# A change to a kernel

A Trainium2 kernel in raw Bass. Each change is traced through the code before it is run; then its result is given, and at the end why.

## The inputs

From the reference program:

~~~python
D_MODEL = 1024
BATCH = 1
SEQ = 512
DEPTH = 2
CHUNK = 64
Q_BLOCK = 128
ATT_HEADS = 8
ATT_HEAD_DIM = 64
ATT_WIDTH = ATT_HEADS * ATT_HEAD_DIM
IDX_HEADS = 8
IDX_HEAD_DIM = 64
TOPK_MAX = 256
POOL_GROUPS = 4
POOL_GROUP_DIM = 64
POOL_WIDTH = POOL_GROUPS * POOL_GROUP_DIM
POOL_WINDOWS = (2, 4, 8, 16)
CONV_WIDTH = 256
CONV_KERNEL = 31
MIX_WIDTH = ATT_WIDTH + POOL_WIDTH + CONV_WIDTH
IN_SIZES = (ATT_WIDTH, ATT_WIDTH, ATT_WIDTH,
            IDX_HEADS * IDX_HEAD_DIM, IDX_HEAD_DIM, IDX_HEADS,
            POOL_WIDTH,
            2 * CONV_WIDTH)
N_IN = sum(IN_SIZES)
N_GROUPS = 4
EXPERTS_PER_GROUP = 4
EXPERT_HIDDEN = 512
TOP_K_EXPERTS = 2
EPS = 1e-6
kernel_name = "hybrid_dsa_pool_conformer_hiermoe"
_drawn_inputs = setup_inputs
def setup_inputs(seed: int = 0) -> dict:
    key = jax.random.key(seed)
    ks = jax.random.split(key, 24)
    f32 = jnp.float32
    n = lambda k, shape: jax.random.normal(k, shape, f32)
    L, D, G, E, H = DEPTH, D_MODEL, N_GROUPS, EXPERTS_PER_GROUP, EXPERT_HIDDEN
    return {
        "x": n(ks[0], (BATCH, SEQ, D)),
        "norm1_g": 1.0 + 0.02 * n(ks[1], (L, D)),
        "w_in": n(ks[2], (L, D, N_IN)) * D ** -0.5,
        "pool_w": n(ks[3], (L, POOL_GROUPS, POOL_GROUP_DIM, POOL_GROUP_DIM)) * POOL_GROUP_DIM ** -0.5,
        "pool_scale": 1.0 + 0.02 * n(ks[4], (L, POOL_WIDTH)),
        "dw_w": n(ks[5], (L, CONV_KERNEL, CONV_WIDTH)) * CONV_KERNEL ** -0.5,
        "dw_b": 0.02 * n(ks[6], (L, CONV_WIDTH)),
        "conv_ln_g": 1.0 + 0.02 * n(ks[7], (L, CONV_WIDTH)),
        "conv_ln_b": 0.02 * n(ks[8], (L, CONV_WIDTH)),
        "pw_w": n(ks[9], (L, CONV_WIDTH, CONV_WIDTH)) * CONV_WIDTH ** -0.5,
        "pw_b": 0.02 * n(ks[10], (L, CONV_WIDTH)),
        "w_out": n(ks[11], (L, MIX_WIDTH, D)) * MIX_WIDTH ** -0.5,
        "norm2_g": 1.0 + 0.02 * n(ks[12], (L, D)),
        "rg_w": n(ks[13], (L, D, G)) * D ** -0.5,
        "rg_b": 0.01 * n(ks[14], (L, G)),
        "re_w": n(ks[15], (L, D, G * E)) * D ** -0.5,
        "re_b": 0.01 * n(ks[16], (L, G * E)),
        "w_gate": n(ks[17], (L, G, E, D, H)) * D ** -0.5,
        "w_up": n(ks[18], (L, G, E, D, H)) * D ** -0.5,
        "w_down": n(ks[19], (L, G, E, H, D)) * H ** -0.5,
        "final_g": 1.0 + 0.02 * n(ks[20], (D,)),
    }
def setup_inputs(seed=0):
    import zlib
    import numpy as np
    out = dict(_drawn_inputs(seed))
    spreads = {}
    factors = {'re_b': 2.879, 'final_g': 2.957}
    for name, (base, spread) in spreads.items():
        noise = np.random.default_rng([zlib.crc32(name.encode()), seed]).standard_normal(out[name].shape)
        drawn = base * np.exp(spread * noise) if base else spread * noise
        out[name] = __import__('jax').numpy.asarray(drawn.astype(out[name].dtype))
    for name, factor in factors.items():
        out[name] = (out[name] * factor).astype(out[name].dtype)
    return out
~~~

## The kernel

This version passes the check below. Parts that the changes do not touch are left out, as marked.

~~~python
from contextlib import ExitStack
import numpy as np
import concourse.bass as bass
from concourse import mybir
F32 = mybir.dt.float32
F32R = mybir.dt.float32r
I32 = mybir.dt.int32
ALU = mybir.AluOpType
ACT = mybir.ActivationFunctionType
AX = mybir.AxisListType.X
P = 128
D = 1024
SEQ = 512
DEPTH = 2
TT = SEQ // P
# ... lines 16 to 18 left out
TOPK = min(256, SEQ // 4)
ROUNDS = TOPK // 8
CW = 256
TAPS = 31
NG, NE, TOPE = 4, 4, 2
E = NG * NE
HID = 512
EPS = 1e-6
ATT_SCALE = float(HD) ** -0.5
IDX_SCALE = float(HD) ** -0.5 * float(HEADS) ** -0.5
NEG_INADM, NEG_TAKEN, NEG_TEST = -3.0e38, -3.4e38, -3.3e38
MASKED = -1.0e30
G_CONV, G_QI, G_KI, G_K, G_Q, G_V = range(6)
GROUPS = [(2376, 512), (1536, 512), (2048, 328), (512, 512), (0, 512), (1024, 512)]
PIECES_GROUP = 4
PIECES_IN = PIECES_GROUP * len(GROUPS)
PIECES_MIX = PIECES_IN + 8
# ... lines 36 to 42 stand in the diff
TILES = E + EXTRA
KEYS = [P * (b + 1) for b in range(TT)]
SC_AT = [None, 0, 256, 640]
SCORES = 1152
UNITS = TT * HEADS
VECS = TAPS + 5
V_DWB, V_LNG, V_LNB, V_PWB, V_PSC = range(TAPS, TAPS + 5)
C_ID, C_TRI, C_ONE, C_IOTA = 0, 128, 256, 384
C_REV, C_TOK, C_PW, C_PH = 512, 516, 520, 522
C_N = C_PH + 32
A_HROW = 0
A_QT, A_KT = 0, 2048
A_V = 4096
A_KI = 6144
A_P = A_KI
A_HPAD = 7168
A_ACC = A_HPAD + 2 * 542
# ... lines 60 to 69 left out
def trunk(nc, t, out):
    with ExitStack() as ctx:
        def sb(name, shape, dt=F32):
            return ctx.enter_context(nc.sbuf_tensor(name, shape, dt))
        def sem(name):
            return ctx.enter_context(nc.semaphore(name))
        arena = sb("arena", [P, A_N])
        x = sb("x_sb", [P, TT, D])
        a_hi = sb("a_hi", [P, DC, SEQ], F32R)
        a_lo = sb("a_lo", [P, DC, SEQ], F32R)
# ... lines 80 to 90 left out
        chan = sb("chan", [P, DEPTH, 2, VECS])
# ... lines 92 to 99 left out
        ovx = sb("ovx", [P, EXTRA + 1], I32)
        gates = sb("gates", [P, TOPE, TT])
        ps = ctx.enter_context(nc.psum_tensor("ps", [P, 8, 512], F32))
        h2d = [nc.dram_tensor(f"h2_rows{l}", (SEQ, D), F32, kind="Internal").ap() for l in range(DEPTH)]
        yd = nc.dram_tensor("y_rows", (TILES * P, D), F32, kind="Internal").ap()
        def ar(at, n, *dims):
            v = arena[:, at:at + n]
            if len(dims) == 2:
                return v.rearrange("p (a n) -> p a n", a=dims[0])
            return v
        hrow = ar(A_HROW, 4096, TT, D)
        qT, kT = ar(A_QT, 2048, 4, SEQ), ar(A_KT, 2048, 4, SEQ)
        qiT, v_sb = ar(A_V, 2048, 4, SEQ), ar(A_V, 2048, 4, SEQ)
        kiT, wT = ar(A_KI, 512), ar(A_KI + 512, 512)
        hpad = ar(A_HPAD, 1084, 2, 542)
        acc = ar(A_ACC, 1024, 2, SEQ)
        sq = ar(A_SQ, 1024, 2, SEQ)
        u = ar(A_U, 1056, 2, 528)
        ut = ar(A_UT, 1056, 2, 528)
        mask = [arena[:, A_MB0:A_MB0 + P]] + [arena[:, A_SC + SC_AT[b]:A_SC + SC_AT[b] + KEYS[b]] for b in range(1, TT)]
        lsb = ar(A_L, 1024, 2, 512)
# ... lines 121 to 126 stand in the diff
        slu, act = ar(A_V + 1024, HID), ar(A_V + 1536, HID)
        ysb = ar(A_Y, D)
        yc = [ar(at, D) for at in (A_HROW + 2 * D, A_HROW + 3 * D, A_P, A_ACC, A_SQ, A_V, A_V + D, A_PT)]
        squares = ar(A_L, D)
        lgT = ar(A_P, SEQ)
        slot_hot = ar(A_P, TT * TOPE * P, TT * TOPE, P)
        ident = cst[:, C_ID:C_ID + P]
        ones = cst[:, C_ONE:C_ONE + P]
        tri = cst[:, C_TRI:C_TRI + P]
        side = [acc, sq, hpad[:, :, 30:542], u[:, :, 16:528], ut[:, :, 16:528], pT] + [
            hrow[:, tt, :].rearrange("p (a n) -> p a n", a=2) for tt in range(TT)] + [
            ar(A_P, 1024, 2, 512), ar(A_SC, 1024, 2, 512)]
        SIDE_MIX, SIDE_ROWS = 6, 10
        at = A_SC
        R = {}
        for name, dims in (("lg", (TT, 20)), ("gd", (TT, 4)), ("ge", (TT, 4)), ("ei", (TT, 4)), ("t4", (TT, 4)), ("og", (TT, 4)),
# ... lines 143 to 146 left out
                           ("c2", (TOPE, TT)), ("d2", (TOPE, TT)), ("ex", (E,)), ("cum", (E,)), ("base", (E,)), ("oe", (EXTRA,)),
# ... lines 148 to 154 left out
            R[name] = view
            at += n
        R["cmp"] = R["tb"].rearrange("p a b c -> p (a b c)")[:, 0:EXTRA * E].rearrange("p (j e) -> p j e", j=EXTRA)
        assert at <= A_SC + SCORES, at
        head = sb("head", [P, 2, 16])[:]
        cst_in, chan_in, rout_in, pbd_in, x_in, pads, warmed = sem("cst_in"), sem("chan_in"), sem("rout_in"), sem("pbd_in"), [sem(f"x_in{tt}") for tt in range(TT)], sem("pads"), sem("warmed")
        chan_t, chan_set, rw_split = sem("chan_t"), sem("chan_set"), sem("rw_split")
        dve_step = sem("dve_step")
        raw_in = [sem(f"raw_in{s}") for s in range(RAW)]
        side_in = [sem(f"side_in{s}") for s in range(0, RING_E - RAW, SHARE)]
        w_hi_set, w_lo_set, w_used = sem("w_hi_set"), sem("w_lo_set"), sem("w_used")
        gain_in, ssq_set, ms_set, rms_set, hrow_set = (sem(n) for n in ("gain_in", "ssq_set", "ms_set", "rms_set", "hrow_set"))
        ht_ready, ht_hi, ht_lo = sem("ht_ready"), sem("ht_hi"), sem("ht_lo")
        proj_ready = sem("proj_ready")
        qi_set, ki_set, u_set, sig_set, glu_set, k_set, q_set, v_set = (
# ... lines 170 to 176 stand in the diff
            sem(n) for n in ("pool_ready", "mean_ready", "ln_d", "ln_sq", "var_ready", "ln_ms", "ln_rms", "ln_n", "ln_y", "pw_ready"))
        o_hi_set, o_lo_set, pw_hi, pw_lo, pool_hi, pool_lo = (
            sem(n) for n in ("o_hi_set", "o_lo_set", "pw_hi", "pw_lo", "pool_hi", "pool_lo"))
        out_ready, x_mixed = sem("out_ready"), sem("x_mixed")
        rlog_ready, lgt_set, rtok_ready, exp_in, exp_out, route_set, pos_ready, hot_set, tab_ready, tab_set, ovx_set = (
            sem(n) for n in ("rlog_ready", "lgt_set", "rtok_ready", "exp_in", "exp_out", "route_set", "pos_ready", "hot_set",
                             "tab_ready", "tab_set", "ovx_set"))
        y_zero = sem("y_zero")
        h2_stored = sem("h2_stored")
        yc_in = [sem(f"yc_in{tt}") for tt in range(TT)]
        x_moe, out_done = sem("x_moe"), sem("out_done")
        class Tiles:
            def __init__(self, tag, own_ring):
                self.xg_in = sem(f"xg_in{tag}")
                self.xt_ready = sem(f"xt_ready{tag}")
                self.xt_hi = sem(f"xt_hi{tag}")
                self.xt_lo = sem(f"xt_lo{tag}")
                self.silu_set = sem(f"silu_set{tag}")
                self.act_set = sem(f"act_set{tag}")
                self.at_ready = sem(f"at_ready{tag}")
                self.at_hi = sem(f"at_hi{tag}")
                self.at_lo = sem(f"at_lo{tag}")
                self.y_set_a = sem(f"y_set_a{tag}")
                self.y_set_v = sem(f"y_set_v{tag}")
                self.y_stored = sem(f"y_stored{tag}")
                if own_ring:
                    self.raw_in = [sem(f"raw_in{s}{tag}") for s in range(SPL)]
                    self.w_hi_set, self.w_lo_set, self.w_used = sem(f"w_hi_set{tag}"), sem(f"w_lo_set{tag}"), sem(f"w_used{tag}")
# ... lines 205 to 210 left out
        slot_of, turn, before = [], [], []
# ... lines 212 to 218 left out
        def place(S, i, n, w=1024):
# ... lines 220 to 226 left out
        def landed(S, i, n):
# ... lines 228 to 233 left out
            return side_in[(slot_of[m] - RAW) // SHARE], cnt(i, 32 * SHARE, 32 * SHARE * (turn[m] - back))
        def load(sp, S, i, n, sources, w=1024):
# ... lines 236 to 244 left out
            for a, src in enumerate(sources):
                sp.dma_start(dst[:, a, :], src).then_inc(landed(S, i, n)[0], 16)
# ... lines 247 to 259 left out
        def hi(eng, S, i, n, w=1024):
# ... lines 261 to 263 left out
            nc.scalar.activation(split_slot(w_hi, n, w), place(S, i, n, w), ACT.Copy).then_inc(S.w_hi_set, 1)
        def lo(eng, S, i, n, w=1024):
# ... lines 266 to 282 left out
        def _(sp):
            for tt in range(TT):
                sp.dma_start(x[:, tt, :], t["x"][0, tt * P:(tt + 1) * P, :]).then_inc(x_in[tt], 16)
            for l in range(DEPTH):
# ... lines 287 to 305 left out
                if l == 0:
                    sp.wait_ge(y_zero, 16 * EXTRA)
# ... lines 308 to 329 left out
                extra = sp.value_load(ovx[0:1, EXTRA:EXTRA + 1], min_val=0, max_val=EXTRA)
                with sp.If(extra > 0):
                    sp.wait_ge(main.w_lo_set, n)
                    for j in range(EXTRA):
# ... lines 334 to 338 left out
                    sp.wait_ge(over[l].w_lo_set, EXTRA * PIECES_E)
# ... lines 340 to 344 left out
        def _(pool):
            g = nc.gpsimd
            g.memset(warm[:], 1.0).then_inc(pads, 1)
            def gain_load(k):
                src = t["final_g"] if k == 2 * DEPTH else t["norm2_g" if k % 2 else "norm1_g"][k // 2]
                pool.dma_start(gain[:], src.partition_broadcast(P)).then_inc(gain_in, 16)
            gain_load(0)
            pool.dma_start(cst[:], t["shape_constants"]).then_inc(cst_in, 16)
            pool.dma_start(vrows[0:TAPS], t["dw_w"].rearrange("l k c -> k l c")).then_inc(chan_in, 16)
            for row, name in ((V_DWB, "dw_b"), (V_LNG, "conv_ln_g"), (V_LNB, "conv_ln_b"), (V_PWB, "pw_b"), (V_PSC, "pool_scale")):
                pool.dma_start(vrows[row:row + 1], t[name].unsqueeze(0)).then_inc(chan_in, 16)
            for v in (hpad[:, :, 0:30], u[:, :, 0:16], ut[:, :, 0:16], pbd[:], acc):
                g.memset(v, 0.0).then_inc(pads, 1)
            g.memset(mask[0], 0.0).then_inc(pads, 1)
            pool.wait_ge(pads, 7)
            g.memset(arena[0:CHUNK, A_MB0 + CHUNK:A_MB0 + P], MASKED).then_inc(pads, 1)
            pool.dma_start(rb[:, :, 0:NG], t["rg_b"].partition_broadcast(P)).then_inc(rout_in, 16)
            pool.dma_start(rb[:, :, NG:20], t["re_b"].partition_broadcast(P)).then_inc(rout_in, 16)
            for l in range(DEPTH):
                pool.dma_start(rw[:, l, :, 0:NG], t["rg_w"][l].rearrange("(c p) n -> p c n", p=P),
                               allow_slow_non_contiguous=True).then_inc(rout_in, 16)
                pool.dma_start(rw[:, l, :, NG:20], t["re_w"][l].rearrange("(c p) n -> p c n", p=P),
                               allow_slow_non_contiguous=True).then_inc(rout_in, 16)
                for h in range(2):
                    pool.dma_start(pbd[h * 64:(h + 1) * 64, l, :, h * 64:(h + 1) * 64],
                                   t["pool_w"][l, h::2].rearrange("g c d -> c g d")).then_inc(pbd_in, 16)
            for j in range(EXTRA):
                pool.dma_start(yd[(E + j) * P:(E + j + 1) * P, :], acc.rearrange("p a n -> p (a n)")).then_inc(y_zero, 16)
            for l in range(DEPTH):
# ... lines 374 to 379 stand in the diff
                for tt in range(TT):
                    pool.wait_ge(hrow_set, 4 * k + tt + 1)
                    pool.dma_start(h2d[l][tt * P:(tt + 1) * P, :], hrow[:, tt, :]).then_inc(h2_stored, 16)
                gain_load(k + 1)
                pool.wait_ge(tab_set, l + 1)
                pool.wait_ge(h2_stored, 16 * TT * (l + 1))
                def gather(S, col, i, c):
                    if i is not None or c > 0:
                        pool.wait_ge(S.xt_ready, cnt(i, 4, 2 * c))
                    pool.indirect_dma_start(xg, None, h2d[l], bass.IndirectOffsetOnAxis(ap=tab[:, col:col + 1], axis=0)
                                            ).then_inc(S.xg_in, 16)
                def store(S, tile, i, c):
                    pool.wait_ge(S.y_set_a, cnt(i, 2, c))
                    pool.wait_ge(S.y_set_v, cnt(i, 2, c))
                    pool.dma_start(yd[tile * P:(tile + 1) * P, :], ysb).then_inc(S.y_stored, 16)
# ... lines 395 to 401 left out
                extra = pool.value_load(ovx[0:1, EXTRA:EXTRA + 1], min_val=0, max_val=EXTRA)
                with pool.If(extra > 0):
                    pool.wait_ge(y_zero, 16 * EXTRA)
                    pool.wait_ge(main.xt_ready, 2 * (E + 1) * (l + 1))
                    for j in range(EXTRA):
                        gather(over[l], E + j, None, j)
                        store(over[l], E + j, None, j + 1)
                    pool.wait_ge(over[l].y_stored, 16 * EXTRA)
                if l == 0:
                    pool.wait_ge(y_zero, 16 * EXTRA)
# ... lines 412 to 417 left out
        def _(pe):
# ... lines 419 to 516 left out
            for l in range(DEPTH):
# ... lines 518 to 522 left out
                pe.wait_ge(glu_set, 2 * (l + 1))
# ... lines 524 to 536 left out
                             start=True, stop=True).then_inc(dots_ready, 1)
                pe.wait_ge(u_set, 2 * (l + 1))
                pe.wait_ge(widx_set, l + 1)
                project(l, G_K, [0, 1, 2, 3])
                pe.wait_ge(relu_set, 24 * (l + 1))
                project(l, G_Q, [4, 5, 6, 7])
                pe.wait_ge(k_set, 4 * (l + 1))
                project(l, G_V, [0, 1, 2, 3])
                pe.wait_ge(q_set, 4 * (l + 1))
                def turn_o(b):
                    pe.wait_ge(o_set, TT * l + b + 1)
                    if b:
                        pe.wait_ge(o_lo_set, TT * l + b)
                    for j in range(4):
                        mm = T.transpose(ps[:, 2, j * P:(j + 1) * P], osb[:, j * P:(j + 1) * P], ident)
# ... lines 552 to 558 stand in the diff
                    if s == 10:
                        pe.wait_ge(ln_sq, 2 * (l + 1))
                        for m in range(2):
                            mm = T.matmul(ps[:, 3, :], ones, sq[:, m, :], start=(m == 0), stop=(m == 1))
                        mm.then_inc(var_ready, 1)
                    if s in (17, 20):
                        m = (17, 20).index(s)
                        if m == 0:
                            pe.wait_ge(ln_y, 2 * (l + 1))
                            pe.wait_ge(pw_in, 16 * (l + 1))
                        else:
                            pe.wait_ge(pw_lo, 2 * l + 1)
                        for c in range(2):
                            mm = T.matmul(ps[:, 3, :], pw[:, c, m * P:(m + 1) * P], sq[:, c, :], start=(c == 0), stop=(c == 1))
                        mm.then_inc(pw_ready, 1)
                    if s in (27, 30):
                        m = (27, 30).index(s)
                        if m == 0:
                            pe.wait_ge(pw_lo, 2 * (l + 1))
                            pe.wait_ge(pool_d, l + 1)
# ... lines 579 to 649 left out
                extra = pe.value_load(ovx[0:1, EXTRA:EXTRA + 1], min_val=0, max_val=EXTRA)
                with pe.If(extra > 0):
# ... lines 652 to 654 left out
                    for j in range(EXTRA):
# ... lines 656 to 660 left out
        def _(sc):
            A = nc.scalar
            def norm_act(k, ready):
                if k:
                    sc.wait_ge(warmed, k)
                A.activation(warm[:, 0:1], warm[:, 1:2], ACT.Sqrt).then_inc(warmed, 1)
                for tt in range(TT + 1):
                    if tt < TT:
# ... lines 669 to 671 left out
                        A.activation(squares, x[:, tt, :], ACT.Square, accum_out=nrm[:, 0, tt:tt + 1]).then_inc(ssq_set, 1)
                    if tt:
                        sc.wait_ge(ms_set, TT * k + tt)
                        A.activation(nrm[:, 2, tt - 1:tt], nrm[:, 1, tt - 1:tt], ACT.Sqrt).then_inc(rms_set, 1)
            def norm_hi(k):
                for c in range(DC):
                    sc.wait_ge(ht_ready, DC * k + c + 1)
                    A.activation(a_hi[:, c, :], ps[:, c, :], ACT.Copy).then_inc(ht_hi, 1)
            def tile_xt(S, i, c):
                for h in range(2):
                    sc.wait_ge(S.xt_ready, cnt(i, 4, 2 * c + h + 1))
                    A.activation(a_hi[:, 4 * h:4 * h + 4, 0:P], ps[:, 2 + h, :].rearrange("p (q n) -> p q n", q=4),
                                 ACT.Copy).then_inc(S.xt_hi, 1)
            def tile_silu(S, i, n):
                sc.wait_ge(S.w_used, cnt(i, RING_E, n + 8))
                A.activation(slu, ps[:, 0, :], ACT.Silu).then_inc(S.silu_set, 1)
            def tile_at(S, i, c):
                sc.wait_ge(S.at_ready, cnt(i, 2, c + 1))
                A.activation(a_hi[:, 0:4, P:2 * P], ps[:, 4, :].rearrange("p (q n) -> p q n", q=4),
                             ACT.Copy).then_inc(S.at_hi, 1)
            def tile_y(S, i, c, n):
# ... lines 693 to 695 left out
                A.activation(ysb[:, 0:512], ps[:, 5, :], ACT.Copy).then_inc(S.y_set_a, 1)
            for l in range(DEPTH):
                n0 = l * PIECES_L
                if l == 0:
                    sc.wait_ge(pads, 1)
                else:
                    for j in range(4):
                        hi(sc, main, None, n0 + j)
                norm_act(2 * l, (lambda tt: sc.wait_ge(x_in[tt], 16)) if l == 0 else
                         (lambda tt: sc.wait_ge(x_moe, 2 * TT * (l - 1) + 2 * (tt + 1))))
                if l == 0:
                    for j in range(4):
                        hi(sc, main, None, j)
                norm_hi(2 * l)
                for j in range(4, 8):
                    hi(sc, main, None, n0 + j)
# ... lines 712 to 722 stand in the diff
                A.copy(wT[64:72, :], ps[64:72, 0, :]).then_inc(ki_set, 1)
                for m in range(2):
                    bank_ready(sc, l, G_KI, 1 + m)
                    A.copy(u[:, m, 16:528], ps[:, 1 + m, :]).then_inc(u_set, 1)
                sc.wait_ge(wt_ready, l + 1)
                A.activation(widx[:].rearrange("p t h -> p (t h)"), ps[:, 3, 0:TT * HEADS], ACT.Copy,
                             scale=IDX_SCALE).then_inc(widx_set, 1)
                sc.wait_ge(glu_set, 2 * (l + 1))
                for v in range(24):
                    b = v % 3 + 1
                    sc.wait_ge(dots_ready, 24 * l + v + 1)
                    if v >= 2:
                        sc.wait_ge(idx_acc, 24 * l + v - 1)
                    A.activation(lsb[:, v % 2, 0:KEYS[b]], ps[:, 4 + v % 4, 0:KEYS[b]], ACT.Relu).then_inc(relu_set, 1)
                    if v % 6 == 5:
                        hi(sc, main, None, n0 + 12 + v // 6)
                for j in range(16, 20):
                    hi(sc, main, None, n0 + j)
                for m in range(4):
                    bank_ready(sc, l, G_K, m)
# ... lines 743 to 748 stand in the diff
                def o_hi(b):
                    sc.wait_ge(ot_ready, TT * l + b + 1)
                    A.activation(a_hi[:, 0:4, b * P:(b + 1) * P], ps[:, 2, :].rearrange("p (q n) -> p q n", q=4),
                                 ACT.Copy).then_inc(o_hi_set, 1)
                def other(s):
                    if s == 1:
                        for j in range(4):
                            hi(sc, main, None, n0 + PIECES_IN + j)
                    if s == 8:
                        for m in range(2):
                            sc.wait_ge(ln_d, 2 * l + m + 1)
                            A.activation(sq[:, m, :], acc[:, m, :], ACT.Square).then_inc(ln_sq, 1)
                    if s == 12:
                        sc.wait_ge(ln_ms, l + 1)
                        A.activation(ln_t[:, 1, :], ln_t[:, 0, :], ACT.Sqrt).then_inc(ln_rms, 1)
                    if s == 15:
                        for m in range(2):
                            sc.wait_ge(ln_n, 2 * l + m + 1)
                            A.activation(sq[:, m, :], acc[:, m, :], ACT.Silu, scale=chan[:, l, m, V_LNG:V_LNG + 1],
                                         bias=chan[:, l, m, V_LNB:V_LNB + 1]).then_inc(ln_y, 1)
                    if s in (18, 21):
                        m = (18, 21).index(s)
                        sc.wait_ge(pw_ready, 2 * l + m + 1)
                        A.activation(a_hi[:, 6 + m, :], ps[:, 3, :], ACT.Identity,
                                     bias=chan[:, l, m, V_PWB:V_PWB + 1]).then_inc(pw_hi, 1)
                    if s in (28, 31):
                        m = (28, 31).index(s)
                        sc.wait_ge(pool_ready, 2 * l + m + 1)
                        A.activation(a_hi[:, 4 + m, :], ps[:, 3, :], ACT.Copy,
                                     scale=chan[:, l, m, V_PSC:V_PSC + 1]).then_inc(pool_hi, 1)
                for s in range(UNITS + 1):
                    if s < UNITS:
# ... lines 781 to 784 left out
                        A.activation(prob[:, s % 2, 0:K], lsb[:, s % 2, 0:K], ACT.Exp, bias=stat[:, 1, s:s + 1],
                                     scale=ATT_SCALE, accum_out=stat[:, 2, s:s + 1]).then_inc(exp_set, 1)
                    if s == 0:
                        for m in range(4):
                            bank_ready(sc, l, G_V, m)
                            A.copy(v_sb[:, m, :], ps[:, m, :]).then_inc(v_set, 1)
                    if s >= 1:
# ... lines 792 to 796 left out
                        A.copy(pT[:, w % 2, 0:K], ps[:, 6 + w % 2, 0:K]).then_inc(pt_set, 1)
# ... lines 798 to 806 left out
                A.copy(lgT[0:20, :], ps[0:20, 0, :]).then_inc(lgt_set, 1)
                for q in range(2):
                    sc.wait_ge(exp_in, 2 * l + q + 1)
                    A.activation((R["ge"], R["fe"])[q], (R["gd"], R["fx"])[q], ACT.Exp).then_inc(exp_out, 1)
# ... lines 811 to 837 left out
                extra = sc.value_load(ovx[0:1, EXTRA:EXTRA + 1], min_val=0, max_val=EXTRA)
                with sc.If(extra > 0):
                    sc.wait_ge(main.w_used, (l + 1) * PIECES_L)
                    sc.wait_ge(main.y_stored, 16 * E * (l + 1))
                    for j in range(EXTRA):
# ... lines 843 to 851 left out
                    sc.wait_ge(over[l].w_used, EXTRA * PIECES_E)
            norm_act(2 * DEPTH, lambda tt: sc.wait_ge(x_moe, 2 * TT * (DEPTH - 1) + 2 * (tt + 1)))
        @block.vector
        def _(ve):
# ... lines 856 to 861 left out
            def norm_rows(k, make=lambda tt: None):
                for tt in range(TT + 2):
                    if tt < TT:
                        make(tt)
                    if 1 <= tt <= TT:
                        ve.wait_ge(ssq_set, TT * k + tt)
                        V.tensor_scalar(nrm[:, 1, tt - 1:tt], nrm[:, 0, tt - 1:tt], 1.0 / D, EPS, ALU.mult, ALU.add).then_inc(ms_set, 1)
                    if tt >= 2:
# ... lines 870 to 874 left out
                        V.scalar_tensor_tensor(out=hrow[:, w, :], in0=x[:, w, :], scalar=nrm[:, 3, w:w + 1], in1=gain[:],
                                               op0=ALU.mult, op1=ALU.mult).then_inc(hrow_set, 1)
            def add_mixed(l, tt):
                for h in range(2):
# ... lines 879 to 883 left out
                    V.tensor_tensor(xs, ps[:, 2 * tt + h, :], xs, ALU.add).then_inc(x_mixed, 1)
                ve.wait_ge(x_mixed, 8 * l + 2 * (tt + 1))
            def add_experts(l, tt):
                ve.wait_ge(yc_in[tt], 32 * (l + 1))
                for k in range(TOPE):
                    if k:
                        ve.wait_ge(x_moe, 2 * TT * l + 2 * tt + 1)
                    V.scalar_tensor_tensor(out=x[:, tt, :], in0=yc[TOPE * tt + k], scalar=gates[:, k, tt:tt + 1],
                                           in1=x[:, tt, :], op0=ALU.mult, op1=ALU.add).then_inc(x_moe, 1)
                ve.wait_ge(x_moe, 2 * TT * l + 2 * (tt + 1))
            def norm_lo(k):
                for c in range(DC):
                    ve.wait_ge(ht_hi, DC * k + c + 1)
                    V.tensor_tensor(a_lo[:, c, :], ps[:, c, :], a_hi[:, c, :].bitcast(F32), ALU.subtract).then_inc(ht_lo, 1)
            def topk_round(l, r):
                for b in range(1, TT):
                    s = 6 * r + b - 1
                    if s >= 3:
                        ve.wait_ge(topk_step, 99 * l + s - 2)
                    V.max(top8[:, b - 1, :], mask[b]).then_inc(topk_step, 1)
                for b in range(1, TT):
# ... lines 905 to 920 stand in the diff
                    ve.wait_ge(u_set, 2 * (l + 1))
                    link(V.tensor_tensor(ut[:, :, 16:528], u[:, :, 16:528], u[:, :, 15:527], ALU.add))
                if part == 1:
                    link(V.tensor_tensor(pl, ut[:, :, 16:528], ut[:, :, 14:526], ALU.add))
                if part == 2:
                    V.tensor_copy(ut[:, 1, 16:20], pl[:, 1, 0:4])
                    link(V.tensor_tensor(ut[:, 1, 20:528], pl[:, 1, 4:512], pl[:, 1, 0:508], ALU.add))
                if part == 3:
                    link(V.tensor_tensor(pl[64:128, 1, :], ut[64:128, 1, 16:528], ut[64:128, 1, 8:520], ALU.add))
                    V.tensor_tensor(head[0:64], ut[0:64, :, 16:32], table[0:64], ALU.mult)
                    link(V.tensor_tensor(head[64:128], pl[64:128, :, 0:16], table[64:128], ALU.mult))
                if part in (4, 5):
                    m = part - 4
                    for r, s in ((slice(0, 64), ut[0:64, m, 16:528]), (slice(64, 128), pl[64:128, m, :])):
                        ins = V.scalar_tensor_tensor(out=ut[r, m, 16:528], in0=s, scalar=cst[r, C_PW + m:C_PW + m + 1],
                                                     in1=u[r, m, 16:528], op0=ALU.mult, op1=ALU.subtract)
                    link(ins)
                if part == 6:
                    V.tensor_tensor(ut[:, :, 16:32], head, u[:, :, 16:32], ALU.subtract).then_inc(pool_d, 1)
            def route(l):
# ... lines 941 to 946 left out
                link(V.tensor_tensor(R["lg"], ps[:, 1, 0:P].rearrange("p (t n) -> p t n", t=TT)[:, :, 0:20],
                                     rb[:, l, :].unsqueeze(1).to_broadcast([P, TT, 20]), ALU.add))
                def first_of_largest(d, hot):
                    link(V.scalar_tensor_tensor(out=R["t4"], in0=d, scalar=0.0, in1=rev, op0=ALU.is_ge, op1=ALU.mult))
# ... lines 951 to 957 left out
                link(V.tensor_tensor(R["pr"], R["lg"][:, :, NG:20].rearrange("p t (g i) -> p t g i", g=NG), og4, ALU.mult))
                link(V.tensor_reduce(R["ei"], R["pr"].rearrange("p t g i -> p t i g"), AX, ALU.add))
# ... lines 960 to 962 left out
                link(V.scalar_tensor_tensor(out=R["f2"], in0=R["o1"], scalar=NEG_INADM, in1=R["fd"], op0=ALU.mult, op1=ALU.add))
# ... lines 964 to 967 left out
                for k, o in enumerate((R["o1"], R["o2"])):
                    ins = V.tensor_tensor(R["m12"][:, k].rearrange("p t (g i) -> p t g i", g=NG), og4,
                                          o.unsqueeze(2).to_broadcast([P, TT, NG, NE]), ALU.mult)
                link(ins)
                V.tensor_tensor(R["ms"][:, 0:TT * E].rearrange("p (t e) -> p t e", t=TT), R["m12"][:, 0], R["m12"][:, 1],
                                ALU.add).then_inc(route_set, 1)
                link(V.tensor_tensor(R["tm"], cst[:, C_IOTA:C_IOTA + E].unsqueeze(1).unsqueeze(1).to_broadcast(by_expert),
                                     R["m12"], ALU.mult))
                link(V.tensor_reduce(R["e2"], R["tm"], AX, ALU.add))
                V.tensor_scalar(R["d2"], R["e2"], float(1 - E), None, ALU.add)
                ve.wait_ge(exp_out, 2 * l + 2)
                link(V.tensor_reduce(R["gs"], R["ge"], AX, ALU.add))
                link(V.scalar_tensor_tensor(out=R["den"], in0=R["fe"], scalar=1.0, in1=R["gs"], op0=ALU.add, op1=ALU.mult))
                link(V.reciprocal(gates[:, 0, :], R["den"]))
                V.tensor_tensor(gates[:, 1, :], gates[:, 0, :], R["fe"], ALU.mult)
# ... lines 983 to 985 left out
                V.tensor_tensor(R["tm"], here, R["m12"], ALU.mult)
                link(V.tensor_scalar(R["ex"], count, 128.0, None, ALU.is_gt))
                for q in (256.0, 384.0):
                    link(V.scalar_tensor_tensor(out=R["ex"], in0=count, scalar=q, in1=R["ex"], op0=ALU.is_gt, op1=ALU.add))
                V.tensor_reduce(R["p2"], R["tm"], AX, ALU.add)
                link(V.tensor_tensor_scan(R["cum"], cst[:, C_ONE:C_ONE + E], R["ex"], 0.0, ALU.mult, ALU.add))
# ... lines 992 to 994 left out
                V.scalar_tensor_tensor(out=R["k2"], in0=R["p2"], scalar=384.0, in1=R["k2"], op0=ALU.is_ge, op1=ALU.add)
                link(V.tensor_tensor(R["tb"], R["base"].unsqueeze(1).unsqueeze(1).to_broadcast(by_expert), R["m12"], ALU.mult))
                V.tensor_tensor(R["c2"], R["k2"], R["v2"], ALU.add)
                link(V.tensor_reduce(R["b2"], R["tb"], AX, ALU.add))
                V.scalar_tensor_tensor(out=R["p2"], in0=R["c2"], scalar=-128.0, in1=R["p2"], op0=ALU.mult, op1=ALU.add)
                link(V.tensor_tensor(R["b2"], R["b2"], R["c2"], ALU.add))
                link(V.tensor_tensor(R["b2"], R["b2"], R["d2"], ALU.subtract))
                link(V.tensor_tensor(R["b2"], R["b2"], R["v2"], ALU.mult))
                link(V.tensor_tensor(R["e2"], R["e2"], R["b2"], ALU.add))
                for k in range(TOPE):
                    for tt in range(TT):
                        q = TT * k + tt
                        V.tensor_scalar(slot_hot[:, q, :], cst[:, C_IOTA:C_IOTA + P], R["p2"][:, k, tt:tt + 1], None, ALU.is_equal)
                        V.scalar_tensor_tensor(out=R["hot"][:, q, :], in0=cst[:, C_IOTA:C_IOTA + TILES],
                                               scalar=R["e2"][:, k, tt:tt + 1],
                                               in1=cst[:, C_TOK + tt:C_TOK + tt + 1].to_broadcast([P, TILES]),
                                               op0=ALU.is_equal, op1=ALU.mult).then_inc(hot_set, 1)
                for k in range(TOPE):
                    V.scalar_tensor_tensor(out=yidx[:].rearrange("p (t k) -> p k t", k=TOPE)[:, k, :], in0=R["e2"][:, k, :],
                                           scalar=float(P), in1=R["p2"][:, k, :], op0=ALU.mult, op1=ALU.add)
                ve.wait_ge(tab_ready, l + 1)
                V.tensor_copy(tab[:], ps[:, 3, 0:TILES]).then_inc(tab_set, 1)
                V.tensor_copy(ovx[:, EXTRA:EXTRA + 1], R["cum"][:, E - 1:E])
                link(V.tensor_tensor(R["cmp"], R["cum"].unsqueeze(1).to_broadcast([P, EXTRA, E]),
                                     cst[:, C_IOTA:C_IOTA + EXTRA].unsqueeze(2).to_broadcast([P, EXTRA, E]), ALU.is_le))
                link(V.tensor_reduce(R["oe"], R["cmp"], AX, ALU.add))
                V.tensor_scalar(ovx[:, 0:EXTRA], R["oe"], float(E - 1), None, ALU.min).then_inc(ovx_set, 1)
# ... lines 1022 to 1026 left out
            def tile_mul(S, i, c):
                ve.wait_ge(S.silu_set, cnt(i, 2, c + 1))
                V.tensor_tensor(act, ps[:, 1, :], slu, ALU.mult).then_inc(S.act_set, 1)
# ... lines 1030 to 1038 left out
            for l in range(DEPTH):
# ... lines 1040 to 1050 left out
                        lo(ve, main, None, n0 + j)
                for j in range(4, 8):
                    lo(ve, main, None, n0 + j)
                if l == 0:
                    ve.wait_ge(chan_t, 1)
                    V.tensor_copy(chan[:].rearrange("p l h v -> p (l h v)"), ps[:, 4, 0:4 * VECS]).then_inc(chan_set, 1)
                    ve.wait_ge(pads, 8)
                for m in range(2):
                    ve.wait_ge(sig_set, 2 * l + m + 1)
                    V.tensor_tensor(hpad[:, m, 30:542], ps[:, m, :], lsb[:, m, :], ALU.mult).then_inc(glu_set, 1)
                ve.wait_ge(glu_set, 2 * (l + 1))
                if l == 0:
                    ve.wait_ge(chan_set, 1)
                    ve.wait_ge(rout_in, 16 * (2 + 2 * DEPTH))
                    link(V.tensor_copy(rw_hi[:], rw[:]))
# ... lines 1066 to 1078 stand in the diff
                    ve.wait_ge(relu_set, 24 * l + v + 1)
                    src, w = lsb[:, v % 2, 0:KEYS[b]], widx[:, b, h:h + 1]
                    if h == 0:
                        V.tensor_scalar(mask[b], src, w, None, ALU.mult).then_inc(idx_acc, 1)
                    else:
                        ve.wait_ge(idx_acc, 24 * l + v - 2)
                        V.scalar_tensor_tensor(out=mask[b], in0=src, scalar=w, in1=mask[b],
                                               op0=ALU.mult, op1=ALU.add).then_inc(idx_acc, 1)
                    if v % 6 == 5:
                        lo(ve, main, None, n0 + 12 + v // 6)
                ve.wait_ge(idx_acc, 24 * (l + 1))
                for b in range(1, TT):
                    V.memset(mask[b][0:CHUNK, KEYS[b] - CHUNK:KEYS[b]], NEG_INADM).then_inc(inadm_set, 1)
                ve.wait_ge(inadm_set, 3 * (l + 1))
                for r in range(ROUNDS):
# ... lines 1094 to 1102 stand in the diff
                def o_lo(b):
                    ve.wait_ge(o_hi_set, TT * l + b + 1)
                    V.tensor_tensor(a_lo[:, 0:4, b * P:(b + 1) * P], ps[:, 2, :].rearrange("p (q n) -> p q n", q=4),
                                    a_hi[:, 0:4, b * P:(b + 1) * P].bitcast(F32), ALU.subtract).then_inc(o_lo_set, 1)
                def o_rows(b):
                    ve.wait_ge(pv_ready, UNITS * l + 8 * b + 8)
                    link(V.reciprocal(rinv[:], stat[:, 2, 8 * b:8 * b + 8]))
                    if b:
                        ve.wait_ge(ot_ready, TT * l + b)
                    V.tensor_tensor(osb.rearrange("p (h d) -> p h d", h=HEADS), ps[:, b % 2, :].rearrange("p (h d) -> p h d", h=HEADS),
                                    rinv[:].unsqueeze(2).to_broadcast([P, HEADS, HD]), ALU.mult).then_inc(o_set, 1)
                def other(s):
                    if s == 1:
                        for j in range(4):
                            lo(ve, main, None, n0 + PIECES_IN + j)
                    if s == 7:
                        ve.wait_ge(mean_ready, l + 1)
                        for m in range(2):
                            V.scalar_tensor_tensor(out=acc[:, m, :], in0=ps[:, 3, :], scalar=-1.0 / CW, in1=acc[:, m, :],
                                                   op0=ALU.mult, op1=ALU.add).then_inc(ln_d, 1)
                    if s == 11:
                        ve.wait_ge(var_ready, l + 1)
                        V.tensor_scalar(ln_t[:, 0, :], ps[:, 3, :], 1.0 / CW, EPS, ALU.mult, ALU.add).then_inc(ln_ms, 1)
# ... lines 1126 to 1128 left out
                    if s == 14:
                        link(V.reciprocal(ln_t[:, 0, 256:512], ln_t[:, 1, 256:512]))
                        for m in range(2):
                            V.tensor_tensor(acc[:, m, :], acc[:, m, :], ln_t[:, 0, :], ALU.mult).then_inc(ln_n, 1)
                    if s in (19, 22):
                        m = (19, 22).index(s)
                        ve.wait_ge(pw_hi, 2 * l + m + 1)
                        V.scalar_tensor_tensor(out=a_lo[:, 6 + m, :], in0=ps[:, 3, :], scalar=chan[:, l, m, V_PWB:V_PWB + 1],
                                               in1=a_hi[:, 6 + m, :].bitcast(F32), op0=ALU.add, op1=ALU.subtract).then_inc(pw_lo, 1)
                    if s in (29, 32):
                        m = (29, 32).index(s)
                        ve.wait_ge(pool_hi, 2 * l + m + 1)
                        V.scalar_tensor_tensor(out=a_lo[:, 4 + m, :], in0=ps[:, 3, :], scalar=chan[:, l, m, V_PSC:V_PSC + 1],
                                               in1=a_hi[:, 4 + m, :].bitcast(F32), op0=ALU.mult, op1=ALU.subtract).then_inc(pool_lo, 1)
                for s in range(UNITS):
                    b = s // HEADS
                    if s == HEADS:
                        ve.wait_ge(topk_step, 99 * (l + 1))
                    ve.wait_ge(qk_ready, UNITS * l + s + 1)
                    if s >= 2:
                        ve.wait_ge(exp_set, UNITS * l + s - 1)
                    V.tensor_tensor_reduce(lsb[:, s % 2, 0:KEYS[b]], ps[:, 4 + s % 2, 0:KEYS[b]], mask[b], 1.0, -3.0e38,
# ... lines 1151 to 1161 stand in the diff
                        o_lo((s - 13) // HEADS)
                    other(s)
                    if 15 <= s < 25 and s not in (19, 22):
                        pooling(l, s - 15 - (s > 19) - (s > 22))
                o_rows(TT - 1)
                other(UNITS)
                o_lo(TT - 1)
                for j in range(4, 12):
                    lo(ve, main, None, n0 + PIECES_IN + j)
                norm_rows(2 * l + 1, lambda tt: add_mixed(l, tt))
                norm_lo(2 * l + 1)
                route(l)
                n = n0 + PIECES_MIX
                te, tx = E * l, (E + 1) * l
                tile_xt(main, None, tx)
# ... lines 1177 to 1200 left out
                extra = ve.value_load(ovx[0:1, EXTRA:EXTRA + 1], min_val=0, max_val=EXTRA)
                with ve.If(extra > 0):
                    ve.wait_ge(main.w_used, (l + 1) * PIECES_L)
                    ve.wait_ge(main.y_stored, 16 * E * (l + 1))
                    for j in range(EXTRA):
# ... lines 1206 to 1217 left out
def shape_constants():
# ... lines 1219 to 1224 left out
    c[:, C_TOK:C_TOK + TT] = np.arange(SEQ).reshape(TT, P).T
# ... lines 1226 to 1230 left out
def kernel(**inputs):
# ... lines 1232 to 1241 left out
    out = nc.dram_tensor("out_0", (1, SEQ, D), F32, kind="ExternalOutput").ap()
# ... lines 1243 to 1245 left out
~~~

## The check

Each version is built for the chip and then run in the instruction-level simulator with its race detector on. The run must end, and the outputs must be finite and agree with the reference within bounds. A version can fail by a data race, a semaphore race, a deadlock, NaN or inf, wrong values, a read of memory that it has not written, or a refusal by the build. The simulator fills memory that was never written with NaN and refuses most reads of bytes that still belong to an earlier tile. The race detector takes semaphore waits and drains, with what follows from them, as order. Queue order serves between TensorE's matmuls and transposes, except in the row-tile case below; on another engine it does not order a compute instruction's write after an earlier compute instruction's read, whatever the distance. It also counts as data races, when nothing orders them, two engines on one PSUM bank and 32-partition quadrant, reads included; two matmuls from different row tiles of one tiling mode into one bank and quadrant; and two Pool instructions in which different Q7 cores both read or both write the same 16 partitions, the cores being counted from each operand's start partition. A wait on an engine's compute instruction covers its earlier compute instructions. Most reads of SBUF or PSUM bytes last written under another tensor's name are refused, padding included.

## Change 1, to the kernel above

~~~diff
--- before.py
+++ after.py
@@ -36,7 +36,7 @@
 PIECES_E = 12
 PIECES_L = PIECES_MIX + E * PIECES_E
 RAW = 12
-SHARE = 3
+SHARE = 6
 RING_E = 2 * RAW
 SPL = 4
 EXTRA = (TOPE * SEQ - E) // P
@@ -121,6 +121,7 @@
         prob = ar(A_P, 1024, 2, 512)
         pT = ar(A_PT, 1024, 2, 512)
         osb = ar(A_O, 512)
+        product = ar(A_QT, 2048, 4, SEQ)
         vrows = ar(A_PT, DEPTH * CW, DEPTH, CW)
         pl = ln_t = hpad[:, :, 30:542]
         xg = ar(A_V, D)
@@ -170,7 +171,7 @@
             sem(n) for n in ("qi_set", "ki_set", "u_set", "sig_set", "glu_set", "k_set", "q_set", "v_set"))
         wt_ready, widx_set, dots_ready, relu_set, idx_acc, inadm_set, topk_step = (
             sem(n) for n in ("wt_ready", "widx_set", "dots_ready", "relu_set", "idx_acc", "inadm_set", "topk_step"))
-        conv_tap, pool_d, pw_in = sem("conv_tap"), sem("pool_d"), sem("pw_in")
+        conv_mul, conv_sum, conv_tap, pool_d, pw_in = sem("conv_mul"), sem("conv_sum"), sem("conv_tap"), sem("pool_d"), sem("pw_in")
         qk_ready, logit_set, negmax_set, exp_set, pt_ready, pt_set, pv_ready, o_set, ot_ready = (
             sem(n) for n in ("qk_ready", "logit_set", "negmax_set", "exp_set", "pt_ready", "pt_set", "pv_ready", "o_set", "ot_ready"))
         pool_ready, mean_ready, ln_d, ln_sq, var_ready, ln_ms, ln_rms, ln_n, ln_y, pw_ready = (
@@ -374,6 +375,11 @@
                 if l:
                     pool.wait_ge(pw_ready, 2 * l)
                 pool.dma_start(pw[:], t["pw_w"][l].rearrange("(c p) n -> p c n", p=P)).then_inc(pw_in, 16)
+                for k in range(1, TAPS):
+                    pool.wait_ge(conv_mul, TAPS * l + k + 1)
+                    if k >= 2:
+                        pool.wait_ge(conv_sum, (TAPS - 1) * l + k - 1)
+                    g.tensor_tensor(acc[:, 0, :], acc[:, 0, :], product[:, k % 4, :], ALU.add).then_inc(conv_sum, 1)
                 k = 2 * l + 1
                 pool.wait_ge(hrow_set, 4 * k)
                 gain_load(k)
@@ -552,7 +558,8 @@
                     mm.then_inc(ot_ready, 1)
                 def other(s):
                     if s == 6:
-                        pe.wait_ge(conv_tap, 2 * TAPS * (l + 1))
+                        pe.wait_ge(conv_sum, (TAPS - 1) * (l + 1))
+                        pe.wait_ge(conv_tap, TAPS * (l + 1))
                         for m in range(2):
                             mm = T.matmul(ps[:, 3, :], ones, acc[:, m, :], start=(m == 0), stop=(m == 1))
                         mm.then_inc(mean_ready, 1)
@@ -712,11 +719,26 @@
                 for m in range(2):
                     bank_ready(sc, l, G_CONV, 2 + m)
                     A.activation(lsb[:, m, :], ps[:, 2 + m, :], ACT.Sigmoid).then_inc(sig_set, 1)
+                def taps(a, b):
+                    for k in range(a, b):
+                        src, w = hpad[:, 0, k:k + SEQ], chan[:, l, 0, k:k + 1]
+                        if k == 0:
+                            sc.wait_ge(glu_set, 2 * l + 1)
+                            if l == 0:
+                                sc.wait_ge(y_zero, 16 * EXTRA)
+                            A.activation(acc[:, 0, :], src, ACT.Identity, scale=w,
+                                         bias=chan[:, l, 0, V_DWB:V_DWB + 1]).then_inc(conv_mul, 1)
+                        else:
+                            if k >= 5:
+                                sc.wait_ge(conv_sum, (TAPS - 1) * l + k - 4)
+                            A.activation(product[:, k % 4, :], src, ACT.Copy, scale=w).then_inc(conv_mul, 1)
                 for j in range(8, 12):
                     hi(sc, main, None, n0 + j, 2 * GROUPS[G_KI][1])
+                    taps(5 * (j - 8), 5 * (j - 7))
                 for m in range(4):
                     bank_ready(sc, l, G_QI, m)
                     A.copy(qiT[:, m, :], ps[:, 4 + m, :]).then_inc(qi_set, 1)
+                taps(20, TAPS)
                 bank_ready(sc, l, G_KI, 0)
                 A.copy(kiT[0:64, :], ps[0:64, 0, :]).then_inc(ki_set, 1)
                 A.copy(kiT[64:128, :], ps[0:64, 0, :]).then_inc(ki_set, 1)
@@ -743,6 +765,7 @@
                     A.copy(kT[:, m, :], ps[:, m, :]).then_inc(k_set, 1)
                 for j in range(20, 24):
                     hi(sc, main, None, n0 + j)
+                sc.wait_ge(conv_sum, (TAPS - 1) * (l + 1))
                 for m in range(4):
                     bank_ready(sc, l, G_Q, m)
                     A.copy(qT[:, m, :], ps[:, 4 + m, :]).then_inc(q_set, 1)
@@ -905,16 +928,15 @@
                     ve.wait_ge(topk_step, 99 * l + 6 * r + 3 + b - 1 - 2)
                     V.match_replace(mask[b], top8[:, b - 1, :], mask[b], NEG_TAKEN).then_inc(topk_step, 1)
             def conv(l, k):
-                for m in range(2):
-                    src, w = hpad[:, m, k:k + SEQ], chan[:, l, m, k:k + 1]
-                    if k == 0:
-                        ve.wait_ge(y_zero, 16 * EXTRA)
-                        V.tensor_scalar(acc[:, m, :], src, w, chan[:, l, m, V_DWB:V_DWB + 1], ALU.mult, ALU.add
-                                        ).then_inc(conv_tap, 1)
-                    else:
-                        ve.wait_ge(conv_tap, 2 * TAPS * l + 2 * k + m - 1)
-                        V.scalar_tensor_tensor(out=acc[:, m, :], in0=src, scalar=w, in1=acc[:, m, :],
-                                               op0=ALU.mult, op1=ALU.add).then_inc(conv_tap, 1)
+                src, w = hpad[:, 1, k:k + SEQ], chan[:, l, 1, k:k + 1]
+                if k == 0:
+                    ve.wait_ge(y_zero, 16 * EXTRA)
+                    V.tensor_scalar(acc[:, 1, :], src, w, chan[:, l, 1, V_DWB:V_DWB + 1], ALU.mult, ALU.add
+                                    ).then_inc(conv_tap, 1)
+                else:
+                    ve.wait_ge(conv_tap, TAPS * l + k)
+                    V.scalar_tensor_tensor(out=acc[:, 1, :], in0=src, scalar=w, in1=acc[:, 1, :],
+                                           op0=ALU.mult, op1=ALU.add).then_inc(conv_tap, 1)
             def pooling(l, part):
                 table = cst[:, C_PH:C_PH + 32].rearrange("p (m n) -> p m n", m=2)
                 if part == 0:
@@ -1066,13 +1088,12 @@
                     V.tensor_tensor(rw_lo[:], rw[:], rw_hi[:].bitcast(F32), ALU.subtract).then_inc(rw_split, 1)
                 tap = 0
                 for j in range(8, 12):
-                    for k in range(3):
+                    for k in range(7):
                         conv(l, tap)
                         tap += 1
                     lo(ve, main, None, n0 + j, 2 * GROUPS[G_KI][1])
-                for k in range(8):
-                    conv(l, tap)
-                    tap += 1
+                for k in range(tap, TAPS):
+                    conv(l, k)
                 ve.wait_ge(widx_set, l + 1)
                 for v in range(24):
                     h, b = v // 3, v % 3 + 1
@@ -1094,9 +1115,6 @@
                     if r < 12 and r % 3 != 2:
                         lo(ve, main, None, n0 + 16 + r // 3 * 2 + r % 3)
                     topk_round(l, r)
-                    if r >= 11:
-                        conv(l, tap)
-                        tap += 1
                 for b in range(1, TT):
                     ve.wait_ge(topk_step, 99 * l + 96 - 2 + b - 1)
                     V.tensor_scalar(mask[b], mask[b], NEG_TEST, MASKED, ALU.is_gt, ALU.mult).then_inc(topk_step, 1)
@@ -1151,11 +1169,6 @@
                                            ALU.add, ALU.max, stat[:, 0, s:s + 1]).then_inc(logit_set, 1)
                     ve.wait_ge(logit_set, UNITS * l + s + 1)
                     V.tensor_scalar(stat[:, 1, s:s + 1], stat[:, 0, s:s + 1], -ATT_SCALE, None, ALU.mult).then_inc(negmax_set, 1)
-                    while tap < TAPS and s >= 1:
-                        conv(l, tap)
-                        tap += 1
-                        if tap % 2:
-                            break
                     if s >= 10 and (s - 10) % HEADS == 0:
                         o_rows((s - 10) // HEADS)
                     if s >= 13 and (s - 13) % HEADS == 0:
~~~

### Trace

1. The diff, in order.
- `SHARE` 3 to 6: `side_in` has `range(0, 12, 6)`, two semaphores instead of four; the thresholds in `landed` double.
- `product`: a view of `arena` at `A_QT`, columns 0 to 2047, four blocks of 512, aliasing `qT` and the first two rows of `hrow`.
- Semaphores `conv_mul` and `conv_sum` are new.
- Pool: 30 adds per layer into `acc[:, 0, :]`.
- PE `other(6)`: waits on `conv_sum` and on a halved `conv_tap`.
- ScalarE: `taps`, 31 activations per layer, in batches 5, 5, 5, 5 and 11.
- ScalarE: a `conv_sum` wait before the `qT` copies.
- VectorE `conv`: only half m=1.
- VectorE: seven taps per piece j, then the rest; the taps in the top-k rounds and attention units are removed.

2. Semaphore total. `side_in` loses two and two are created, so the total is what it was. No limit is newly approached.

3. `SHARE = 6`. Each piece sends two DMAs of 16 into one `side_in`. One turn of six slots gives 6·32 = 192 = `32 * SHARE`, matching the threshold. Slots 12 to 17 share one semaphore and 18 to 23 the other. Can a next-turn increment fill the count early? A slot is reloaded only after its present piece has been split, and that split waited for the whole group's turn. So the count is full before any later increment, provided that `load` gates reuse on consumption; those lines (236 to 244) are left out. The turn arithmetic (`back`, lines 228 to 233) is also left out. 192 expert pieces over 24 slots give eight turns to each slot, so the groups stay level if the slots are walked in order.

4. Can the larger group deadlock? The split of slot 18 now waits for slots up to 23, and the places of slots 22 and 23 are `A_P` and `A_SC`, used by routing. A cycle would need ScalarE to reach slot 18 before supplying `exp_out` to `route`. The expert pieces begin in or before the raw slots, and `SPL = 4` suggests few splits ahead of use; the lines that place these splits are left out. From the other side, slot 17 of turn t is freed by a piece 24 earlier, which is before slot 12 of turn t in order. The printed lines show no cycle.

5. ScalarE tap 0. `sc.wait_ge(glu_set, 2 * l + 1)`: VectorE increments this after writing `hpad[:, 0, 30:542]`. A wait covers that engine's earlier instructions, so it also covers the copy into `chan` (layer 0) and VectorE's `pads, 8` wait. Hence the padding `hpad[:, :, 0:30]` and Pool's zeroing of `acc` precede the reads and the write. Columns k to k+511 reach 541 at k=30, inside 542. The y-zero DMAs read `acc`; `y_zero` ≥ 16·7 covers them in layer 0, and layer 1 is later on the same engine. Both m halves of the sigmoid come before `taps`, so the wait on `glu_set` cannot wait on later ScalarE work.

6. Layer 1, `acc` as a side slot and as a `yc` buffer. May ScalarE overwrite it while VectorE still splits a weight from it? The `glu_set` wait covers VectorE's `lo` and `add_experts`, and each `lo` waited for ScalarE's own `hi`, so ScalarE's read is also ordered before its write. The DMA writes preceded those reads. Closed by the same wait.

7. First writes of `product`. For k=1 to 4 the blocks are 1, 2, 3 and 0, with no `conv_sum` wait. The bytes last held `hrow` rows 0 and 1, which PE transposes. `norm_hi` on ScalarE waited `ht_ready` up to `DC * k + 8`, the last transposes, so the rows are dead. The norm1 rows are not stored to DRAM: the `h2d` stores wait on `4 * k + tt + 1` with odd k. In layer 1 the older `qT` readers, weight loads and row stores precede VectorE's rewrite of `hrow`, which precedes those transposes. `product` is a view under the name `arena`, so no foreign-tensor read arises.

8. The handshake, layer 0.
- Pool k=1 waits `conv_mul` ≥ 2: taps 0 and 1 are done, and it adds block 1.
- Pool k=2 waits `conv_mul` ≥ 3 and `conv_sum` ≥ 1, so `acc` is settled.
- ScalarE k=5 writes block 1 after `conv_sum` ≥ 1, the add of tap 1.
- ScalarE k=17 writes block 1 after `conv_sum` ≥ 13, the add of tap 13, which read block 1.
- Last: ScalarE k=30, block 2, waits 26; Pool k=30 waits `conv_mul` ≥ 31 and `conv_sum` ≥ 29, then makes 30.
- Layer 1: bases 31 and 30. Pool k=1 waits 33; ScalarE k=5 waits 31; the end is 62 and 60.
Every count matches one increment. Only ScalarE raises `conv_mul` and only Pool raises `conv_sum`, so no mixture can satisfy a wait.

9. Pool's k=1 add has no `conv_sum` wait. In layer 1, is its write after Pool's layer 0 use? ScalarE tap 0 is already past PE's full `conv_sum` wait and the layer's end, and Pool waits on ScalarE. The operands are fp32 SBUF of equal shape, legal for GpSimd, with no PSUM. Start partitions are all 0, so each core meets its own 16 partitions; successive adds are also separated by waits, as the Trainium skill's GPSIMD page asks between dependent Pool instructions.

10. Activation operands. `ACT.Identity` with pointer scale and bias, and `ACT.Copy` with pointer scale, are within the form `func(scale * in + bias)` that the Trainium skill's ScalarE page gives. Input, output and scalars are SBUF fp32.

11. Deadlock through Pool's new place. Pool now holds back `gain_load(2l+1)` until all taps are made. ScalarE's taps need glu (VectorE), Pool's adds and the weights. The `pw` load and every constant load precede the loop of adds. The layer's second gain is consumed only in `norm_rows(2l+1)`, after attention. In layer 1 Pool waits `pw_ready` 2 for an event of layer 0. VectorE's part needs no ScalarE tap before `widx_set`, which ScalarE reaches after `taps(20, TAPS)`. No cycle.

12. Reuse of `product` as `qT`. `sc.wait_ge(conv_sum, (TAPS - 1) * (l + 1))` comes before the first `A.copy(qT...)`; Pool's last read is then complete. `kT` at column 2048 begins past the region, and `qiT` is at 4096. Closed.

13. VectorE half. Tap k waits `conv_tap` ≥ 31l + k, exactly the taps before it. The loop gives 28 taps over j=8 to 11, then `range(28, 31)` finishes, so `conv_tap` reaches 31(l+1), the count PE waits for. The removed blocks held no wait besides those inside `conv`. `acc[:, 1, :]` and `acc[:, 0, :]` are disjoint columns.

14. Readers afterwards. PE's `mean_ready` follows both full counts. VectorE's `ln_d` writes `acc` after `mean_ready`, so Pool's writes are ordered by it. `ln_t` and `pl` overwrite `hpad` at s=11 and s≥16, after `mean_ready` at s=7, which implies every ScalarE tap read. ScalarE's `Square` waits `ln_d`.

15. Values. Tap 0 carries the bias; taps 1 to 30 are each rounded as a product and then added. The sum has the same 31 terms in the same order. Any difference in rounding is of fp32 size, which could only matter to near ties in later routing or top-k.

16. Weighing. Counts, aliasing and engine order close on the printed lines. The riskiest new access is ScalarE writing `product` over `hrow`, closed by `ht_ready` in `norm_hi` before and by the `conv_sum` wait before `qT` after. The remaining doubt is the unseen slot code under `SHARE = 6`. The forecast is that the version passes.

Verdict before the run: it passes the check (chance of passing: 84 in 100).

### Result

The version passed the check.

## Why change 1 passed

A near version failed with a data race:

~~~text
RaceCondition: Single-core race (core 0)
WRITE(arena) without proper synchronization with prior op READ(arena) which is Pool instruction #67, but this WRITE is only synchronized with Pool instructions through #65.
Prior Instruction I-2488 :  PL TensorTensor wait:S[conv_sum]>=27 out=[dt.float32@arena_set+8252:[[16252, 128], [1, 512]]] in=[dt.float32@arena_set+8252:[[16252, 128], [1, 512]], dt.float32@arena_set:[[16252, 128], [1, 512]]] op=AluOpType.add  update:S[conv_sum]++1
Current Instruction I-8468 : ACT TensorCopy wait:S[proj_ready]>=12 out=[dt.float32@arena_set:[[16252, 128], [1, 512]]] in=[dt.float32@ps_set+2048:[[4096, 128], [1, 512]]]  update:S[q_set]++1
~~~

From that version to this one:

~~~diff
--- before.py
+++ after.py
@@ -766,4 +766,5 @@
                 for j in range(20, 24):
                     hi(sc, main, None, n0 + j)
+                sc.wait_ge(conv_sum, (TAPS - 1) * (l + 1))
                 for m in range(4):
                     bank_ready(sc, l, G_Q, m)
~~~

The place that could most easily break is `product`, which shares columns 0 to 2047 of `arena` with `qT`. Pool reads its four blocks while adding taps, and ScalarE later writes `qT` there. ScalarE's own taps do not wait for the last adds: at k=30 the wait is `conv_sum` ≥ 26, so adds 27 to 30 may still be running.

The line that keeps this right is `sc.wait_ge(conv_sum, (TAPS - 1) * (l + 1))`, 30 in layer 0 and 60 in layer 1, before the first `A.copy(qT[:, m, :], ...)`.

The near version lacks only that line. Its message names I-2488, a Pool add that waits `conv_sum` ≥ 27, so k=28, reading block 28 % 4 = 0 at offset 0. I-8468 is the ScalarE copy that raises `q_set` and writes the same 512 columns. The message says it is synchronised with Pool only through #65. That is add 26, the last one ScalarE waited for; #67 is add 28. Offset 8252 is `acc` (7168 + 1084).

The rule comes from the check: a write needs a wait that covers the other engine's earlier read. PE's full `conv_sum` wait stands at s == 6, after the Q projection, too late to order the copy.

The trace in hindsight. The forecast was right. Step 12 decided it: it named the `conv_sum` wait before the first `qT` copy as what completes Pool's last read, and the near version's message shows that pair failing without it. Step 8's count, 26 at k=30, is the same bound as the message's #65. No count is wrong, but two sentences go too far. Step 11 says that VectorE needs no ScalarE tap before `widx_set`; if each `lo` waits for ScalarE's `hi`, as step 6 has it, then `lo` at j=9 to 11 also waits behind the ScalarE taps queued before that `hi`, though no cycle follows. Step 9 reads the GPSIMD page too widely: the page asks for a wait where a different core wrote the partitions, which is not so here.

Steps 3 and 4 rested on left-out lines: the reuse gate in `load`, `back` in `landed`, and the placing of the expert splits. Step 6 also leaned on the unprinted body of `lo`. The result settles for the simulator that `SHARE = 6` neither races nor deadlocks, and that step 15's rounding stays within the bounds. What the chip does is not run.

To carry over. When a ring of scratch blocks, paced by a lagging wait between producer and consumer, aliases a buffer written later, check that the later writer waits for the consumer's final count, since the ring's own last wait leaves the final few reads uncovered.
